# A change to a kernel

A Trainium2 kernel in Tile. Each change is traced through the code before it is run; then its result is given, and at the end why.

## The inputs

From the reference program:

~~~python
D_MODEL = 1024
BATCH = 1
SEQ = 256
DEPTH = 2
GRID_W = 64
CTX_LEN = 256
EPS = 1e-6
N_BRANCH = 3
M_HEADS = 4
M_DH = 128
M_WIDTH = M_HEADS * M_DH
M_CHUNK = 128
M_CONV = 3
M_FGATE_BIAS_LO = 3.0
M_FGATE_BIAS_HI = 6.0
A_HEADS = 8
A_NOPE = 64
A_ROPE = 32
A_VDIM = 64
A_QRANK = 384
A_KVRANK = 256
A_WIDTH = A_HEADS * A_VDIM
ATT_SCALE = (A_NOPE + A_ROPE) ** -0.5
Q_BLOCK = 128
ROPE_THETA = 10000.0
G_GROUPS = 4
G_CHUNK = 128
G_WIDTH = 512
G_DG = G_WIDTH // G_GROUPS
N_GROUPS = 4
EXP_PER_GROUP = 4
N_EXPERTS = N_GROUPS * EXP_PER_GROUP
TOP_K = 2
D_EXPERT = 512
IN_SPLIT = (M_WIDTH, M_WIDTH, M_WIDTH, M_WIDTH, 4 * M_HEADS, A_QRANK, A_KVRANK, A_ROPE,
            G_WIDTH, G_WIDTH, D_MODEL, D_MODEL, D_MODEL)
D_IN = sum(IN_SPLIT)
kernel_name = 'hybrid_mlstm_mla_gmlp_hmoe_diffusion_block'
~~~

The reference program's inputs, by name, type and shape:

~~~text
x: float32 [1, 256, 1024]
c: float32 [1, 1024]
ctx: float32 [1, 256, 1024]
c_ctx: float32 [1024]
w_ada: float32 [2, 1024, 6144]
b_ada: float32 [2, 6144]
norm1: float32 [2, 1024]
norm2: float32 [2, 1024]
final_norm: float32 [1024]
w_in: float32 [2, 1024, 6832]
m_conv: float32 [2, 3, 1024]
m_gate_b: float32 [2, 16]
m_norm: float32 [2, 512]
a_qnorm: float32 [2, 384]
a_wuq: float32 [2, 384, 768]
a_kvnorm: float32 [2, 256]
a_wukv: float32 [2, 256, 1024]
g_ws: float32 [2, 4, 128, 128]
g_bs: float32 [2, 4, 128]
g_vnorm: float32 [2, 512]
w_pa: float32 [2, 512, 1024]
w_pb: float32 [2, 512, 1024]
w_pc: float32 [2, 512, 1024]
w_out: float32 [2, 1024, 1024]
r_group: float32 [2, 1024, 4]
r_group_b: float32 [2, 4]
r_expert: float32 [2, 1024, 16]
r_expert_b: float32 [2, 16]
e_w1: float32 [2, 16, 1024, 512]
e_w3: float32 [2, 16, 1024, 512]
e_w2: float32 [2, 16, 512, 1024]
~~~

## The kernel

This version passes the check below. Parts that the changes do not touch are left out, as marked.

~~~python
from contextlib import ExitStack
import numpy as np
import concourse.bass as bass
import concourse.tile as tile
from concourse import mybir
from concourse.bass import ds
from concourse.masks import make_identity
from concourse._compat import with_exitstack
F32 = mybir.dt.float32
F32R = mybir.dt.float32r
BF16 = mybir.dt.bfloat16
I32 = mybir.dt.int32
# ... lines 13 to 17 left out
P = 128
D = 1024
KT = 8
TC = 256
# ... lines 22 to 29 left out
SEGS = ((0, 0, TC), (1, TC, T))
C_BADA, C_N1, C_N2, C_CONV, C_QN, C_KVN, C_MN, C_GVN, C_MGB, C_FN, NVEC = 0, 48, 56, 64, 88, 91, 93, 97, 101, 102, 110
O_MQ, O_MK, O_MV, O_MO, O_MG, O_AQ, O_AKV, O_AKR, O_GU, O_GV, O_BRA, O_BRB, O_BRC = (
    0, 512, 1024, 1536, 2048, 2064, 2448, 2704, 2736, 3248, 3760, 4784, 5808)
PRE0 = 19
HMIX = 3
POOL0 = (4,5,7,10)
GAT = (2, 1)
# ... lines 38 to 46 stand in the diff
PRE1 = 16
POST1 = 22
FIRST0 = ['b2']*4+['a']+['h']*4+['a']*2+['wa']*2+['w']*2+['h']*4+['b2']*4+['e2']*2+['t2']*4
RING0 = ['w']*2+['b2']*4+['wa']*2+['h']*8
# ... lines 51 to 61 stand in the diff
        return self.sb.tile(shape, dt, name=name or tag, tag=tag, bufs=TAGS[tag])
    def s(self, shape, dt, tag, name=None):
        return self.sp.tile(shape, dt, name=name or tag, tag=tag, bufs=SMALL.get(tag, 1))
    def mm(self):
        return self.pm.tile([P, 512], F32, name="mm", tag="mm")
    def bank(self, shape, name):
        return self.ps.tile(shape, F32, name=name, tag="sm")
def preload(g, after, func):
# ... lines 70 to 75 left out
ROWS = dict(a=4, b2=1, cz=1, t2=1, e2=1)
def unit_rows(tag):
    return ROWS.get(tag, 2)
def split_from(g, hi, lo, src, eng=None):
    g.nc.scalar.activation(hi, src, AF.Copy)
    (eng or g.nc.vector).tensor_tensor(lo, src, hi.bitcast(F32), op=ALU.subtract)
class Pipe:
    def __init__(self, g, tags, look, hl_tags):
        self.g, self.tags, self.look, self.hl_tags = g, tags, look, hl_tags
        self.units, self.items, self.raws, self.ready = [], [], {}, []
        self.single, self.half, self.loaded = False, None, 0
        self.pos = self.hl_i = self.pool = self.ahead = 0
    def add(self, key, parts, kt, nk, kind=""):
# ... lines 89 to 91 left out
        self.units.append((tag, [p[kt * P:(kt + nk) * P] for p in parts], nk))
        step = 2 if kind != "raw" else nk
        for o in range(0, nk, step):
            self.items.append((key, kt + o, min(step, nk - o), u, o, kind))
        return nk
    def add_matrix(self, key, parts, K, kind=""):
        kt = 0
        while kt < K:
            kt += self.add(key, parts, kt, K - kt, kind)
    def load(self, n):
        while self.loaded < min(n, len(self.units)):
            self.load_unit(self.loaded)
            self.loaded += 1
    def load_unit(self, u):
        g = self.g
        if u in self.raws:
            return
        tag, parts, nk = self.units[u]
        if tag == "x":
            o = 4 * (u % 2)
            raw = g.xT[:, o:o + 4, 0:TC].rearrange("p (r c) f -> p r c f", c=2)
            for c in range(2):
                g.nc.sync.dma_start(raw[:, 0:nk, c, :], parts[0][:, c * TC:(c + 1) * TC].rearrange("(k p) f -> p k f", p=P))
            self.raws[u] = (raw, 512)
            return
        if tag == "ah":
            if self.half is None:
                self.half = g.t([P, 2, 2, 512], F32, "a", "wraw")
                raw = self.half[:, 0]
            else:
                raw, self.half = self.half[:, 1], None
        else:
            raw = g.t([P, unit_rows(tag), 512], F32, tag, "wraw")
        off = 0
        for src in parts:
            w = src.shape[-1]
            g.nc.sync.dma_start(raw[:, 0:nk, off:off + w], src.rearrange("(k p) f -> p k f", p=P))
            off += w
        self.raws[u] = (raw, off)
    def fill(self, n):
        g = self.g
        while len(self.ready) < min(n, len(self.items)):
            _, _, nk, u, o, kind = self.items[len(self.ready)]
            self.load(u + 1 + self.ahead)
            raw, w = self.raws[u]
            if kind == "raw":
                self.ready.append(raw)
# ... lines 139 to 142 left out
            else:
                hi, lo = g.t([P, 2, 512], F32R, "wh", "whi"), g.t([P, 2, 512], F32R, "wl", "wlo")
            self.hl_i += 1
            if kind == "kv":
                for kk in range(nk):
                    split_from(g, hi[:, kk, :].rearrange("p (s h c) -> p h s c", s=2, c=64),
                               lo[:, kk, :].rearrange("p (s h c) -> p h s c", s=2, c=64),
                               raw[:, o + kk, :].rearrange("p (h s c) -> p h s c", s=2, c=64))
            else:
                eng = g.nc.gpsimd if self.pool and self.hl_i in self.pool else None
                n = 1 if self.single else nk
                for i in range(0, nk, n):
                    split_from(g, hi[:, i:i + n, 0:w], lo[:, i:i + n, 0:w], raw[:, o + i:o + i + n, 0:w], eng)
            self.ready.append((hi, lo))
# ... lines 157 to 166 left out
    def matrix(self, key, K):
        kt = 0
        while kt < K:
# ... lines 170 to 173 left out
            if self.g.ticking:
                tick(self.g)
# ... lines 176 to 178 left out
def fm_group(g, key, K, nch, rhs, ncols, evac):
    ps = [g.mm() for _ in range(nch)]
    for kt, nk, (hi, lo) in g.pipe.matrix(key, K):
# ... lines 182 to 188 left out
def tm_group(g, key, K, tiles, lhs, evac):
    ps = [g.mm() for _ in tiles]
    for kt, nk, (hi, lo) in g.pipe.matrix(key, K):
# ... lines 192 to 197 left out
def ada_load(g, l, col, w, k0, nk, tag):
    per = {"a": 8, "wa": 4, "h": 4}[tag] * 256 // w
    res = []
    for k in range(k0, k0 + nk, per):
        raw = g.t([P, per, w], F32, tag, "adw")
        g.nc.sync.dma_start(raw, g.w_ada[l][k * P:(k + per) * P, col:col + w].rearrange("(k p) f -> p k f", p=P))
        res += [raw[:, i, :] for i in range(per)]
    return res
class Ada:
    def __init__(self, g, l, pieces, w=512):
        self.g, self.l, self.pieces, self.w = g, l, pieces, w
        self.k = 0
    def left(self):
        return 2 * len(self.pieces) - self.k // 4
    def load(self, tag, ahead=0):
        k = self.k + 4 * ahead
        return ada_load(self.g, self.l, self.pieces[k // KT] * self.w, self.w, k % KT, 4, tag)
    def step(self, raws=None, hold=False):
        g = self.g
        nc, l, n, w = g.nc, self.l, len(self.pieces), self.w
        if raws is None:
            raws = self.load("wa")
        if self.k == 0:
            self.ps = g.bank([P, w], "adps")
        for raw in raws:
            j, k = self.k // KT, self.k % KT
            r = 32 * (k % 4)
            nc.tensor.matmul(self.ps[r:r + 32, :], g.sc62[:, k, 30 - 2 * j:62 - 2 * j], raw,
                             start=(j == 0 and k < 4), stop=(j == n - 1 and k >= 4))
            self.k += 1
        if not self.left() and not hold:
            self.finish()
    def finish(self):
        g = self.g
        nc, l, n, w = g.nc, self.l, len(self.pieces), self.w
        nch = w // P
        ev = g.t([P, 512], F32, "t2", "ev")[:, 0:w]
        nc.scalar.activation(ev, self.ps, AF.Copy)
        po = g.bank([P, nch, 32], "adpo")
        for c in range(nch):
            nc.tensor.matmul(po[:, c, 0:2 * n], ev[:, c * P:(c + 1) * P], g.lsel[:, 0:2 * n], start=True, stop=True)
        i = 0
        while i < n:
            m = i
            while m + 1 < n and self.pieces[m + 1] == self.pieces[m] + 1:
                m += 1
            a, b = nch * self.pieces[i], nch * (self.pieces[m] + 1)
            nc.vector.tensor_tensor(g.ada[l][:, a:b, :].rearrange("p (j c) s -> p c j s", c=nch),
                                    po[:, :, 2 * i:2 * m + 2].rearrange("p c (j s) -> p c j s", s=2),
# ... lines 247 to 259 stand in the diff
def norm_sums(g, xcols, width, dve_busy=False, ss=None):
    nc = g.nc
    n = len(xcols)
    ss = g.bank([P, 512], "ss") if ss is None else ss
    for i in range(n):
        sq = g.t([P, 512], F32, "t2", "sq")
        if i % 2 == 0 or dve_busy:
            nc.scalar.activation(sq[:, 0:width], xcols[i], AF.Square)
# ... lines 268 to 272 left out
def token_rstd(g, ss, ng, nt, dim, pt):
    nc = g.nc
    sp = g.t([P, 512], F32, "t2", "sp")
# ... lines 276 to 279 left out
    g.last = nc.scalar.activation(rs[:, 0:nt], pt[:, 0:nt], AF.Sqrt, scale=1.0 / dim, bias=g.eps)
    nc.vector.reciprocal(rs[:, 0:nt], rs[:, 0:nt])
    return rs
def norm_rstd(g, xcols, width, dim, ss=None, between=None):
# ... lines 284 to 290 left out
    for i in range(nt):
        nc.tensor.matmul(rr[:, i * P:(i + 1) * P], rs[:, i:i + 1].to_broadcast([P, P]), g.ident, start=True, stop=True)
    return rr
def modulation(g, l, which, A):
    nc = g.nc
    sh, sc, nv = (0, 8, C_N1) if which == 1 else (24, 32, C_N2)
    def scale(k, n):
        nc.vector.scalar_tensor_tensor(A[:, k:k + n, :], g.ada[l][:, sc + k:sc + k + n, :], 1.0,
                                       g.vec[l][:, nv + k:nv + k + n, None].to_broadcast([P, n, 2]), op0=ALU.add, op1=ALU.mult)
    return A, lambda k, s: g.ada[l][:, sh + k, s:s + 1], scale
def norm_mixer(g, l, between=None, then=None):
    nc = g.nc
    rr = norm_rstd(g, [g.xT[:, k, :] for k in range(KT)], T, D, g.ss, between)
# ... lines 304 to 306 left out
    A, B, scale = modulation(g, l, 1, g.s([P, KT, 2], F32, "A"))
    def chunk(k):
        if k % 2 == 0:
            scale(k, 2)
        u = g.t([P, 512], F32, "t2", "u")
        if l and k % HMIX:
            nc.vector.tensor_tensor(u, g.xT[:, k, :], rr, op=ALU.mult)
            for s, a, b in SEGS:
                nc.scalar.activation(u[:, a:b], u[:, a:b], AF.Identity, scale=A[:, k, s:s + 1], bias=B(k, s))
            split_from(g, g.h[k][:, 0, :], g.h[k][:, 1, :], u)
            return
        for s, a, b in SEGS:
            nc.vector.scalar_tensor_tensor(u[:, a:b], g.xT[:, k, a:b], A[:, k, s:s + 1], rr[:, a:b], op0=ALU.mult, op1=ALU.mult)
# ... lines 320 to 326 left out
def rotate(g, dst, src):
# ... lines 328 to 330 left out
    t2 = g.s([P, 256], F32, "rt")
    nc.vector.tensor_tensor(t2[R_LO, :], src[R_HI, :], g.rope[R_HI, 1, :], op=ALU.mult)
    nc.vector.tensor_tensor(dst, t1[R_LO, :], t2[R_LO, :], op=ALU.add)
def attention_proj(g, l):
    nc = g.nc
    w = g.w_in[l]
# ... lines 337 to 340 left out
    def ev1(c, ps):
        if c < 3:
            nc.scalar.activation(aqr[:, c, 0:wq], ps, AF.Copy)
# ... lines 344 to 348 left out
    fm_group(g, "akv", KT, 2, lambda k, c: h_cols(g, k, 0, T), [T, T],
             lambda c, ps: nc.scalar.activation(akr[:, c, :], ps, AF.Copy))
    def normed(raw, rr, n, width, col):
# ... lines 352 to 354 left out
        else:
            hi, lo = [g.t([P, n, width], F32R, "a", "nhl") for _ in range(2)]
        for c in range(n):
            u = g.t([P, 512], F32, "t2", "u")
            nc.vector.scalar_tensor_tensor(u[:, 0:width], raw[:, c, 0:width], g.vec[l][:, col + c:col + c + 1],
# ... lines 360 to 369 left out
    if l == 0:
        qt_ = [g.t([P, 4, 512], F32, "a", "qT") for _ in range(2)]
# ... lines 372 to 376 left out
    def uq(gi):
        def evq(c, ps):
            if c < 2:
                for i in range(2):
                    nc.scalar.activation(qT(gi * 4 + 2 * c + i)[0:64, 0:wq], ps[i * 64:(i + 1) * 64], AF.Copy)
                return
            for i in range(4 if lc else 0):
                nc.scalar.activation(qT(gi * 4 + i)[R_LO, 0:lc], ps[i * 32:(i + 1) * 32, 0:lc], AF.Copy)
            nc.vector.tensor_tensor(rs, ps[:, lc:wq], g.rope[:, 1, :], op=ALU.mult)
            nc.vector.tensor_tensor(rc, ps[:, lc:wq], g.rope[:, 0, :], op=ALU.mult)
        rs, rc = [g.s([P, 256], F32, "rt") for _ in range(2)]
# ... lines 388 to 396 left out
    kt_ = [g.t([P, 4, 512], F32, "a", "kT") for _ in range(2)]
    kT = lambda h: kt_[h // 4][:, h % 4, :]
    va = g.t([P, 4, 512], F32, "a", "va")
    def ukv(gi):
        _, _, (hi, lo) = g.pipe.next(("ukv", gi))
        psk = [g.mm() for _ in range(2)]
# ... lines 403 to 406 left out
        for c in range(2):
            for s in range(2):
                nc.scalar.activation(kt_[gi][0:64, c * 2 + s, :], psk[c][s * 64:(s + 1) * 64, :], AF.Copy)
# ... lines 410 to 417 left out
    for kt in kt_:
        nc.gpsimd.tensor_copy(kt[R_LO, :, :], g.gkr[R_LO, None, :].to_broadcast([32, 4, 512]))
# ... lines 420 to 429 left out
def attention(g, l, hp, qT, kT, va, yb):
# ... lines 431 to 433 left out
    for qt in range(q0, 4):
# ... lines 435 to 438 left out
        for h in (2 * hp, 2 * hp + 1):
# ... lines 440 to 442 left out
            nc.vector.tensor_reduce(mx, sc[:, 0:w], axis=AX.X, op=ALU.max)
            nm = g.s([P, 1], F32, "mx", "nm")
            nc.vector.tensor_scalar(nm, mx, -ASC, None, op0=ALU.mult)
            pr = g.t([P, 512], F32, "e1", "pr")
            rs = g.s([P, 1], F32, "ars")
            last = nc.scalar.activation(pr[:, 0:w], sc[:, 0:w], AF.Exp, scale=ASC, bias=nm, accum_out=rs)
# ... lines 449 to 466 left out
def mlstm_gates(g, l):
# ... lines 468 to 482 left out
    e2 = g.s([P, 4, 2, 4], F32, "ge", "ge2")
    nc.scalar.activation(e2, e, AF.Exp, scale=-1.0)
    e3 = g.s([P, 4, 2, 4], F32, "ge", "ge3")
    nc.scalar.activation(e3, e2, AF.Ln, bias=1.0)
# ... lines 487 to 557 left out
def conv_half(g, l, which):
# ... lines 559 to 562 left out
    def evac(c, ps):
        col = C_CONV + which * 4 + c
        wt = lambda tap: g.vec[l][:, col + 8 * tap:col + 8 * tap + 1]
        z = y[:, c, lo_t:T]
        nc.scalar.activation(z, ps, AF.Copy, scale=wt(1))
# ... lines 568 to 599 left out
def mlstm(g, l, gates, qc, kc, ktok, v1):
# ... lines 601 to 608 left out
    for j in range(4):
        for d in range(2):
# ... lines 611 to 613 left out
            if j < 3:
                kw = g.t([P, NH, 129], F32, "b2", "kw")
                nc.vector.tensor_tensor(kw, v1[:, t], ee[:, 2, j, d, :, None].to_broadcast([P, NH, 129]), op=ALU.mult)
                Cn = g.t([P, NH, 129], F32, "b2", "C")
                for hp in range(2):
                    pc = g.bank([P, 2, 129], "pc")
                    for h in (0, 1):
                        hh = hp * 2 + h
                        nc.tensor.matmul(pc[:, h, :], ktok[:, t, hh * P:(hh + 1) * P], kw[:, hh, :], start=True, stop=True)
                    if j == 0:
                        nc.scalar.activation(Cn[:, hp * 2:hp * 2 + 2, :], pc, AF.Copy)
                    else:
                        for h in (0, 1):
                            hh = hp * 2 + h
                            nc.vector.scalar_tensor_tensor(Cn[:, hh, :], Cst[d][:, hh, :], ee[:, 3, j, d, hh:hh + 1], pc[:, h, :], op0=ALU.mult, op1=ALU.add)
            if need_out:
                if t not in ST:
# ... lines 631 to 633 left out
                    ST[t] = g.t([P, NH, P], F32, "cz", "ST")
                    nc.scalar.activation(ST[t], ps, AF.Copy)
                pw = g.bank([P, NH, P], "pw")
                for h in range(NH):
                    r = d * 4 + h
                    nc.tensor.matmul(pw[:, h, :], g.identb, g.mask[d], start=True, stop=False)
                    nc.tensor.matmul(pw[:, h, :], g.lselb[0:96, r:r + 1].to_broadcast([96, P]), nM[:, j, :], start=False, stop=True)
                W = g.t([P, NH, P], F32, "e1", "W")
                for h in range(NH):
                    last = nc.scalar.activation(W[:, h, :], pw[:, h, :], AF.Exp, bias=a_[:, j, d, h:h + 1])
                PT = g.t([P, NH, P], F32, "e1", "PT")
                nc.vector.tensor_tensor(PT, ST[t], W, op=ALU.mult)
                nd = g.t([P, NH, 129], F32, "b2", "nd")
                for hp in range(2):
                    hsl = slice(hp * 2, hp * 2 + 2)
                    if j > 0:
# ... lines 650 to 652 left out
                        nc.vector.tensor_tensor(nd[:, hsl, :], pi, ee[:, 1, j, d, hsl, None].to_broadcast([P, 2, 129]), op=ALU.mult)
# ... lines 654 to 664 left out
                if t not in done:
                    nc.vector.tensor_tensor(hs[:, t], nd[:, :, 0:128], dn[:, :, None].to_broadcast([P, NH, P]), op=ALU.mult)
                    done.add(t)
                else:
                    hb = g.t([P, NH, P], F32, "e2", "hb")
                    nc.vector.tensor_tensor(hb, nd[:, :, 0:128], dn[:, :, None].to_broadcast([P, NH, P]), op=ALU.mult)
# ... lines 671 to 676 left out
def gate_proj(g, l):
    nc = g.nc
    w = g.w_in[l]
# ... lines 680 to 682 left out
    for off in (O_MO, O_GV):
        dst = g.t([P, 4, 512], F32, "a", "gp")
        tm_group(g, ("gp", off), KT, tiles, lambda k, t: h_cols(g, k, t * P, (t + 1) * P),
                 lambda t, ps, dst=dst: nc.scalar.activation(dst[:, t, :], ps, AF.Copy))
        res.append(dst)
    gu = g.t([P, 4, 512], F32, "a", "gu")
    fm_group(g, "gu", KT, 4, lambda k, c: h_cols(g, k, lo_t, T), [T - lo_t] * 4,
             lambda c, ps: nc.scalar.activation(gu[:, c, lo_t:T], ps, AF.Copy))
    return res[0], res[1], gu
def group_squares(g, ms, src, tiles, eng=None):
    nc = g.nc
    for t in tiles:
        sq = g.t([P, 4, P], F32, "t2", "sqg")
        v = src(t)
        (eng or nc.vector).tensor_tensor(sq, v, v, op=ALU.mult)
        nc.vector.tensor_reduce(ms[:, t, :], sq, axis=AX.X, op=ALU.add)
def gmlp(g, l, gv, gu, ms, after):
# ... lines 700 to 702 left out
    gws = g.t([P, 4, P], F32, "t2", "gws")
    nc.gpsimd.dma_start(gws, g.gws_d[l])
    gbs = g.t([P, 4, P], F32, "t2", "gbs")
    nc.gpsimd.dma_start(gbs, g.gbs_d[l:l + 1].to_broadcast([P, 4, P]))
# ... lines 707 to 712 left out
    with g.tc.issue_after(last.ins):
        last = nc.scalar.activation(sl, sl, AF.Sqrt, scale=1.0 / P, bias=g.eps)
    nc.vector.reciprocal(sl, sl)
    ms = ms[:, 0]
    def gated():
        yc = g.t([P, 4, 512], F32, "a", "yc")
        for t in tiles:
            v = grp(t)
            nc.vector.tensor_tensor(v, v, ms[:, t, :, None].to_broadcast([P, 4, P]), op=ALU.mult)
            ps = g.bank([P, 4, P], "pg")
            for c in range(4):
                nc.tensor.matmul(ps[:, c, :], v[:, c, :], gws[:, c, :], start=True, stop=True)
            y = g.t([P, 4, P], F32, "t2", "yg")
            ts_ = slice(t * P, (t + 1) * P)
            for c in range(4):
                nc.vector.scalar_tensor_tensor(y[:, c, :], ps[:, c, :], g.vec[l][:, C_GVN + c:C_GVN + c + 1], gbs[:, c, :], op0=ALU.mult, op1=ALU.add)
# ... lines 729 to 731 left out
def mlstm_out(g, l, hs, smo, ms, after):
# ... lines 733 to 737 left out
    for t in tiles:
        y = g.t([P, NH, P], F32, "t2", "ym")
        nc.vector.tensor_tensor(y, hs[:, t], ms[:, t, :, None].to_broadcast([P, NH, P]), op=ALU.mult)
        nc.vector.tensor_tensor(y, y, smo[:, t, :].rearrange("p (h c) -> p h c", c=P), op=ALU.mult)
        pt = g.bank([P, 4, P], "pt")
        for c in range(4):
            nc.tensor.transpose(pt[:, c, :], y[:, c, :], g.ident)
        for c in range(4):
            nc.scalar.activation(ya[:, c, t * P:(t + 1) * P], pt[:, c, :], AF.Copy, scale=g.vec[l][:, C_MN + c:C_MN + c + 1])
    return ya
def hi_lo(g, wd, name):
    if wd == T:
        return [g.t([P, 4, T], F32R, "a", name) for _ in range(2)]
    t = g.t([P, 2, 4, wd], F32R, "a", name)
    return t[:, 0], t[:, 1]
def branch(g, l, off, yx, y, mode, yHL=None, between=None):
# ... lines 754 to 759 left out
    for half in range(2):
        sg = [None] * 4
        def ev(c, ps, half=half):
            sg[c] = g.t([P, 512], F32, "b2", "sg")
# ... lines 764 to 770 left out
        def ev2(c, ps, half=half):
            dst = y[half][:, c, 0:wd]
            if mode == 0:
                nc.vector.tensor_tensor(dst, ps, sg[c][:, 0:wd], op=ALU.mult)
            else:
                t = g.t([P, 512], F32, "cz", "bt")
                nc.vector.tensor_tensor(t[:, 0:wd], ps, sg[c][:, 0:wd], op=ALU.mult)
                if mode == 1:
                    nc.vector.tensor_tensor(dst, dst, t[:, 0:wd], op=ALU.add)
                else:
                    nc.vector.tensor_tensor(t[:, 0:wd], dst, t[:, 0:wd], op=ALU.add)
# ... lines 782 to 785 left out
def mixer_seq(g, l):
    w = g.w_in[l]
    cols = lambda m, a, n=512: m[:, a:a + n]
    seq = [("aq", [cols(w, O_AQ, 384), g.w_gk[l]], KT, ""), ("akv", [cols(w, O_AKV, 256)], KT, "")]
# ... lines 790 to 792 left out
    for i in range(2):
        seq += [(("uq", i), [cols(g.w_uq2[l], i * 384, 384)], 3, ""), (("ukv", i), [cols(g.a_wukv[l], i * 512)], 2, "kv")]
# ... lines 795 to 797 left out
    seq += [(("gp", o), [cols(w, o)], KT, "") for o in (O_MO, O_GV)] + [("gu", [cols(w, O_GU)], KT, "")]
    for off, wp in ((O_BRB, g.w_pb), (O_BRC, g.w_pc), (O_BRA, g.w_pa)):
        for half in range(2):
            o = off + half * 512
            seq += [(("br", o), [cols(w, o)], KT, ""), (("pr", o), [cols(wp[l], half * 512)], 4, "")]
    seq += [(("out", i), [cols(g.w_out[l], i * 512)], KT, "") for i in range(2)]
    return seq
def mixer(g, l):
# ... lines 806 to 812 stand in the diff
        for i in range(4):
            for gi in (i, 4 + i):
# ... lines 815 to 830 stand in the diff
            b = Ada(g, 0, (i, 4 + i), 256)
            for gi in b.pieces:
                b.step(raws[gi], True)
            return b
        first = []
        chunk = norm_mixer(g, l, lambda: first.append(modulate(0)), lambda: first[0].finish())
        def pair(i):
            if i:
                modulate(i).finish()
            chunk(2 * i)
            chunk(2 * i + 1)
        pair(0)
        pair(1)
        g.first = [(lambda i=i: pair(i)) for i in range(2, 4)]
    else:
# ... lines 846 to 857 stand in the diff
    group_squares(g, ms[:, 1], lambda t: hs[:, t], out_tiles(l), nc.gpsimd)
    gated, last = gmlp(g, l, gv, gu, ms, last)
    wd = T if l == 0 else TC
    y = []
    def room():
        if l == 0:
            y.append(g.t([P, 4, T], F32, "a", "y"))
        elif not y:
# ... lines 866 to 874 left out
            ys[O_BRA] = mlstm_out(g, l, hs, smo, ms[:, 1], last)
    def early1(p):
        for u in EARLY1[p]:
            g.st.load_unit(u)
    if l:
        g.st = stream_pairs(g)
    branch(g, l, O_BRB, yb, y, 0, between=between)
    if l:
# ... lines 883 to 888 stand in the diff
    if l == 0:
        for k in range(0, KT, 2):
            nc.sync.dma_start(g.xT[:, k:k + 2, :], g.x_t[:, k:k + 2, :])
    branch(g, l, O_BRA, ys[O_BRA], y, 2, yHL)
    if l == 0:
        g.router = router_prep(g, l)
    else:
        early1(6)
    if l == 0:
        z = g.t([P, 512], F32, "cz", "zeros")
        nc.gpsimd.memset(z, 0.0)
        for i in range(4):
            nc.gpsimd.dma_start(g.fsum[i * P:(i + 1) * P, :].rearrange("p (q f) -> p q f", q=2), z[:, None, :].to_broadcast([P, 2, 512]))
    lo_t = 0 if l == 0 else TC
    wd = T - lo_t
    segs = [s for s in SEGS if s[1] >= lo_t]
    for half in range(2):
        def ev(c, ps, half=half):
            j = half * 4 + c
            for s, x0, x1 in segs:
                nc.vector.scalar_tensor_tensor(g.xT[:, j, x0:x1], ps[:, x0 - lo_t:x1 - lo_t], g.ada[l][:, 16 + j, s:s + 1],
                                               g.xT[:, j, x0:x1], op0=ALU.mult, op1=ALU.add)
        fm_group(g, ("out", half), KT, 4,
# ... lines 912 to 918 stand in the diff
    e = g.s([P, 4] + shape[2:], F32, tag)[:, 0:shape[1]]
    w4 = g.w4[:, None, :] if n == 1 else g.w4[:, None, None, :]
    nc.vector.tensor_tensor(e, v, vmax.to_broadcast(shape), op=ALU.is_equal)
    nc.vector.tensor_tensor(e, e, w4.to_broadcast(shape), op=ALU.mult)
    m = g.s([P, 4] + shape[2:-1] + [1], F32, tag + "m")[:, 0:shape[1]]
    nc.vector.tensor_reduce(m, e, axis=AX.X, op=ALU.max)
    nc.vector.tensor_tensor(o, e, m.to_broadcast(shape), op=ALU.is_equal)
def router_prep(g, l):
    nc = g.nc
    segs = SEGS if l == 0 else SEGS[1:]
    rw = g.t([P, KT, 32], F32, "b2", "rw")
    nc.gpsimd.dma_start(rw, g.rw_d[l])
    A, B, scale = modulation(g, l, 2, g.cp.tile([P, KT, 2], F32, name="A2", tag="A2"))
    scale(0, KT)
    rwa = g.t([P, 2, KT, 32], F32, "b2", "rwa")
    for s, _, _ in segs:
        nc.vector.tensor_tensor(rwa[:, s], rw, A[:, :, s:s + 1].to_broadcast([P, KT, 32]), op=ALU.mult)
    pB = g.bank([P, 2], "pB")
    for k in range(KT):
        q = 32 * (k % 4)
        nc.tensor.matmul(pB[q:q + 32, :], rw[:, k, :], g.ada[l][:, 24 + k, :], start=(k < 4), stop=(k >= 4))
# ... lines 940 to 942 left out
    for s in range(2):
        nc.tensor.matmul(pcB[:, s, :], evB[:, s:s + 1].to_broadcast([P, P]), g.lsel, start=True, stop=True)
    cb = g.cp.tile([P, 2, 32], F32, name="cb", tag="cb")
    nc.vector.tensor_tensor(cb, pcB, g.rb[l][:, None, :].to_broadcast([P, 2, 32]), op=ALU.add)
    diag = {}
    ns = len(segs)
    tiles = [g.t([P, 4, P], F32, tag, "diag") for tag in ("e1", "e1", "e2", "e2")[0:2 * ns]]
    for k in range(KT):
        for j, (s, _, _) in enumerate(segs):
            o = k * ns + j
            diag[k, s] = tiles[o // 4][:, o % 4, :]
            nc.gpsimd.tensor_scalar(diag[k, s], g.ident, A[:, k, s:s + 1], None, op0=ALU.mult)
    pb = g.bank([P, P], "pbr")
    nc.tensor.matmul(pb[0:16, :], g.ada[l][:, 24:32, :].rearrange("p a b -> p (a b)"), g.ident, start=True, stop=True)
    br = g.s([16, P], F32, "r8", "br")
    nc.scalar.activation(br, pb[0:16, :], AF.Copy)
    nc.gpsimd.dma_start(g.brd[l], br)
    if l == 0:
        rows = g.t([P, 2, D], F32, "a", "shift")
        rows = {s: [rows[:, s, q * 512:(q + 1) * 512] for q in range(2)] for s in range(2)}
    else:
        rows = {1: [g.t([P, 512], F32, "e2", "shift") for _ in range(2)]}
    for s in rows:
        for q in range(2):
            nc.gpsimd.dma_start(rows[s][q].rearrange("p (k f) -> p k f", f=P),
                                g.brd[l].rearrange("(k s) f -> s k f", s=2)[s:s + 1, q * 4:q * 4 + 4, :].to_broadcast([P, 4, P]))
    return rwa, cb, diag, rows
def route(g, l):
# ... lines 971 to 976 left out
    if l == 0:
        r.xg = [g.t([P, 2, D], F32, "a", "xg") for _ in range(2)]
        for t in r.xg:
            nc.gpsimd.memset(t, 0.0)
    rwa, cb, diag, rows = g.router
# ... lines 982 to 984 left out
    def turned(q):
        res = []
        for i in range(nt):
# ... lines 988 to 991 left out
            res.append(pt.rearrange("p c f -> p (c f)"))
# ... lines 993 to 998 left out
    rs = token_rstd(g, ss, 4, nt, D, g.mm())
# ... lines 1000 to 1002 left out
    le = g.t([P, 512], F32, "t2", "le")
    nc.scalar.activation(le[:, 0:Tm], pl[:, 0:Tm], AF.Copy)
# ... lines 1005 to 1013 left out
    for q in range(2):
        f = slice(q * 512, (q + 1) * 512)
        for i in range(nt):
            h = r.tok[:, i, f] if l else g.t([P, 512], F32, "b2", "htok")
            if WHO[l][q * nt + i] == "1":
                nc.scalar.activation(h, pts[i], AF.Copy, scale=rs[:, i:i + 1])
                nc.gpsimd.tensor_tensor(h, h, rows[seg(i)][q], op=ALU.add)
            else:
                nc.vector.scalar_tensor_tensor(h, pts[i], rs[:, i:i + 1], rows[seg(i)][q], op0=ALU.mult, op1=ALU.add)
# ... lines 1023 to 1031 left out
    sm4 = lambda name, *d: g.s([P, 4] + list(d), F32, name)[:, 0:nt]
    v1 = sm4("v1m", 4, 1)
    nc.vector.tensor_reduce(v1, el, axis=AX.X, op=ALU.max)
    gm = sm4("gm", 1)
    nc.vector.tensor_reduce(gm, gl, axis=AX.X, op=ALU.max)
# ... lines 1037 to 1040 left out
    e2 = sm4("e2r", 4, 4)
    nc.vector.scalar_tensor_tensor(e2, o[0], -3.0e38, el, op0=ALU.mult, op1=ALU.add)
    v2 = sm4("v2m", 4, 1)
    nc.vector.tensor_reduce(v2, e2, axis=AX.X, op=ALU.max)
    first_argmax(g, o[1], e2, v2, s44, "eq")
    r.Ek = Ek = sm("Ek", [P, 2, 4, 4, 4])
    for k in range(2):
        nc.vector.tensor_tensor(Ek[:, k, 0:nt], o[k], sel[:, :, :, None].to_broadcast(s44), op=ALU.mult)
# ... lines 1049 to 1061 left out
    def weights():
# ... lines 1063 to 1065 left out
        nc.vector.tensor_reduce(mc, rk[:, nt, :], axis=AX.X, op=ALU.max)
# ... lines 1067 to 1069 left out
        nc.vector.tensor_tensor(gd[:, :, 0:4], gl, gm.to_broadcast(s4), op=ALU.subtract)
# ... lines 1071 to 1073 left out
        nc.vector.tensor_reduce(gd[:, :, 4:5], d, axis=AX.X, op=ALU.add)
# ... lines 1075 to 1077 left out
        nc.vector.tensor_reduce(gs, ge[:, :, 0:4], axis=AX.X, op=ALU.add)
# ... lines 1079 to 1086 left out
        for k, dst in ((0, r.wE), (1, w2)):
            nc.vector.tensor_tensor(dst, Ek[:, k, 0:nt].rearrange("p t a b -> p t (a b)"), pw[:, :, k:k + 1].to_broadcast([P, nt, 16]), op=ALU.mult)
# ... lines 1089 to 1091 left out
def overflow_tokens(g, r, i, x):
    nc = g.nc
    for q in range(2):
# ... lines 1095 to 1100 left out
        for c in range(4):
            nc.tensor.transpose(pt[:, c, :], row[:, c * P:(c + 1) * P], g.ident)
        nc.scalar.activation(x[q], pt, AF.Copy)
def overflow_expert(g, l, x, e, put):
    nc = g.nc
    def product(ps, lhs, wsrc, K, cols):
        for k in range(K):
            raw = g.s([P, 512], F32, "ow")
# ... lines 1109 to 1123 left out
        py = g.mm()
        product(py, lambda k: gt[:, k, :], g.e_w2, 4, slice(q * 512, (q + 1) * 512))
        put(q, py)
def overflow(g, l, r, cap, put_tile):
    nc = g.nc
    nt = r.nt
    wt = g.s([P, 4, 16], F32, "ovw")
# ... lines 1131 to 1145 left out
def moe_rows(g, r, st, cap=P):
# ... lines 1147 to 1261 left out
    for e in range(NE):
# ... lines 1263 to 1285 left out
        if e == OVER0:
            cnt = nc.values_load(r.mci[0:1, 0:1], min_val=0, max_val=T)
            with g.tc.If(cnt > cap):
                def put(i, acc):
                    for q in range(2):
                        rows = g.fsum[i * P:(i + 1) * P, q * 512:(q + 1) * 512]
# ... lines 1292 to 1315 left out
def moe_chip(g, r, st, cap=64):
# ... lines 1317 to 1322 left out
    def prep(gi):
        oh = g.t([P, 2, 2, P], F32, "e1", "oh2")
# ... lines 1325 to 1330 left out
        x = g.t([P, KT, P], F32, "wh", "x1")
        for q in range(2):
# ... lines 1333 to 1337 left out
            if q == 0:
                nc.scalar.activation(x[:, 0:4, :], pt, AF.Copy)
# ... lines 1340 to 1342 left out
    def weights(oh):
        pc = g.bank([P, 2, P], "pcw")
        for i in range(nt):
            nc.tensor.transpose(pc[:, i, :], oh[:, 1, i, :], g.ident)
        sw = g.s([P, 1], F32, "sw1")
        nc.vector.tensor_reduce(sw, pc.rearrange("p a b -> p (a b)"), axis=AX.X, op=ALU.max)
        C = g.t([P, 2 * P], F32R, "e2", "C")
        nc.vector.tensor_scalar(C, pc.rearrange("p a b -> p (a b)"), 0.0, None, op0=ALU.is_gt)
# ... lines 1351 to 1353 left out
    def second(gi, G, sw, C):
# ... lines 1355 to 1358 left out
        for c in range(4):
            nc.tensor.transpose(pt[:, c, :], G[:, c * P:(c + 1) * P], g.ident)
        gt = g.t([P, 4, P], F32, "b2", "gt")
        nc.scalar.activation(gt, pt, AF.Copy)
        yh = g.t([P, D], F32R, "wl", "yh")
        yl = [None if whole(gi, q) else g.t([P, 512], F32R, "cz", "yl") for q in range(2)]
        for q in range(2):
            py = g.bank([P, 512], "py")
            for kt, nk, raws in paired(st, ("y", gi, q), 4):
                for kk in range(nk):
                    k = kt + kk
                    for s in range(2):
                        hs = slice(s * cap, (s + 1) * cap)
                        nc.tensor.matmul(py[hs, :], gt[:, k, hs], raws[s][:, kk, :], start=(k == 0), stop=(k == 3))
            f = slice(q * 512, (q + 1) * 512)
            if whole(gi, q):
                yw = g.t([P, 512], F32, "cz", "yw")
                nc.scalar.activation(yw, py, AF.Copy, scale=sw)
                continue
            nc.scalar.activation(yh[:, f], py, AF.Copy, scale=sw)
            nc.vector.scalar_tensor_tensor(yl[q], py, sw, yh[:, f].bitcast(F32), op0=ALU.mult, op1=ALU.subtract)
        for q in range(4):
# ... lines 1381 to 1391 left out
            for c in range(2):
                k = q * 2 + c
                to_x(k, pf[:, c, :])
                sq = g.t([P, 512], F32, "t2", "sq")
# ... lines 1396 to 1398 left out
    def to_x(k, f):
        x = g.xT[:, k, TC:T]
        nc.vector.scalar_tensor_tensor(x, f, g.ada[1][:, 40 + k, 1:2], x, op0=ALU.mult, op1=ALU.add)
# ... lines 1402 to 1405 left out
    for gi in range(n):
        x, oh = xs.pop(gi)
        ph = [g.mm() for _ in range(2)]
        for w in range(2):
# ... lines 1410 to 1413 left out
            for kt, nk, raws in paired(st, ("h", gi, w), KT):
                for kk in range(nk):
                    k = kt + kk
                    for s in range(2):
                        hs = slice(s * cap, (s + 1) * cap)
                        nc.tensor.matmul(ph[w][hs, :], x[:, k, hs], raws[s][:, kk, :], start=(k == 0), stop=(k == KT - 1))
        G = g.t([P, 512], F32, "b2", "G")
# ... lines 1421 to 1424 left out
        if gi == 1:
            cnt = nc.values_load(r.mci[0:1, 0:1], min_val=0, max_val=T)
            with g.tc.If(cnt > cap):
                def put(i, acc):
                    for q in range(2):
                        pt = g.bank([P, 4, P], "pt")
                        for c in range(4):
                            nc.tensor.transpose(pt[:, c, :], acc[q][:, c * P:(c + 1) * P], g.ident)
# ... lines 1433 to 1438 left out
    ss = [g.mm()[:, 0:1] for _ in range(nt)]
    second(*pend)
    return ss
def paired(st, key, K):
    kt = 0
    while kt < K:
# ... lines 1445 to 1449 left out
def stream_rows(g):
    n0 = len(FIRST0)
    st = Pipe(g, lambda i: FIRST0[i] if i < n0 else RING0[(i - n0) % len(RING0)], 3, ["w", "a"])
# ... lines 1453 to 1456 left out
    for e in range(NE):
        at = [0, 0]
        while min(at) < KT:
# ... lines 1460 to 1465 left out
def stream_pairs(g):
    n0 = len(FIRST1)
    st = Pipe(g, lambda i: FIRST1[i // 2] if i < 2 * n0 else RING1[(i // 2 - n0) % len(RING1)], 0, [])
    st.ahead = 8
    def add(key, srcs, K, most=4):
        kt = 0
        while kt < K:
            for s in range(2):
                nk = st.add(key + (s,), [srcs[s]], kt, min(most, K - kt), "raw")
            kt += nk
    def ys(gi):
        for q in range(2):
            last = gi == NE // 2 - 1 and q == 1
            add(("y", gi, q), [w2_view(g, 1, 2 * gi + s, q) for s in range(2)], 4, 1 if last else 4)
    for gi in range(NE // 2):
        for w, src in enumerate((g.e_w1, g.e_w3)):
            add(("h", gi, w), [src[1, 2 * gi + s] for s in range(2)], KT)
        if gi:
            ys(gi - 1)
# ... lines 1485 to 1496 stand in the diff
    g.gws_d, g.gbs_d, g.rw_d = gws, gbs, rw
    g.cp = cp = ctx.enter_context(tc.tile_pool(name="cp", bufs=1))
    g.sb = ctx.enter_context(tc.tile_pool(name="sb", bufs=1))
    g.pm = ctx.enter_context(tc.tile_pool(name="pm", bufs=4, space=PSUM))
    g.ps = ctx.enter_context(tc.tile_pool(name="ps", bufs=4, space=PSUM))
    dp = ctx.enter_context(tc.tile_pool(name="dp", bufs=1, space=DRAM))
    g.ticking = False
    g.first = []
    g.ss = None
    def const(name, shape, src=None, dt=F32, eng=None):
        t = cp.tile(shape, dt, name=name, tag=name)
        if src is not None:
# ... lines 1509 to 1515 stand in the diff
        nc.sync.dma_start(g.xT[:, k:k + 4, :], x_t[:, k:k + 4, :])
    preload(g, nc.scalar.activation(g.sc62[:, :, 30:32], cs, AF.Silu), AF.Sqrt)
    g.vec = [const("vec0", [P, NVEC], vecs[0])]
    g.lsel = const("lsel", [P, 32], lsel)
    g.ident = const("ident", [P, P])
    make_identity(nc, g.ident)
    g.ones = const("ones", [P, P])
    nc.gpsimd.memset(g.ones, 1.0)
    g.eps = const("eps", [P, 1])
    nc.gpsimd.memset(g.eps, EPS)
    g.triF = const("triF", [P, P])
    nc.gpsimd.affine_select(g.triF, g.ones, [[1, P]], ALU.is_ge, 0.0, base=0, channel_multiplier=-1)
    g.triB = const("triB", [P, P])
    nc.gpsimd.affine_select(g.triB, g.ones, [[-1, P]], ALU.is_ge, 0.0, base=0, channel_multiplier=1)
    g.anti = const("anti", [P, P])
    nc.gpsimd.affine_select(g.anti, g.ones, [[1, P]], ALU.is_equal, 0.0, base=-(P - 1), channel_multiplier=1)
    g.identb = const("identb", [P, P], dt=BF16)
    nc.vector.tensor_copy(g.identb, g.ident)
    g.onesb = const("onesb", [P, P], dt=BF16)
    nc.vector.tensor_copy(g.onesb, g.ones)
    slt = g.t([P, 512], F32, "t2", "sltf")[:, 0:P]
    nc.vector.tensor_tensor(slt, g.triF, g.ident, op=ALU.subtract)
    g.slt = const("slt", [P, P], dt=BF16)
    nc.vector.tensor_copy(g.slt, slt)
    io = g.t([P, 512], F32, "t2", "iotaf")[:, 0:P]
    nc.gpsimd.iota(io, [[1, P]], base=1, channel_multiplier=0, allow_small_or_imprecise_dtypes=True)
    g.iota = const("iota", [P, P], dt=BF16)
    nc.vector.tensor_copy(g.iota, io)
    g.w4 = const("w4", [P, 4])
    nc.gpsimd.iota(g.w4, [[-1, 4]], base=4, channel_multiplier=0, allow_small_or_imprecise_dtypes=True)
    g.mask = [const(f"mask{d}", [P, P], dt=BF16) for d in range(2)]
    for m, tri in zip(g.mask, (g.triF, g.triB)):
        nc.vector.tensor_scalar(m, tri, -1.0, 1.0e30, op0=ALU.add, op1=ALU.mult)
    io = const("tokens", [P, 4])
    nc.gpsimd.iota(io, [[P, 4]], base=-256, channel_multiplier=1, allow_small_or_imprecise_dtypes=True)
    g.pln = const("pln", [P, 4, 2], dt=BF16)
    nc.vector.memset(g.pln[:, :, 1:2], -BIG)
    nc.vector.tensor_copy(g.pln[:, :, 0:1], io[:, :, None])
    g.lselb = const("lselb", [P, 32], dt=BF16)
    nc.gpsimd.tensor_copy(g.lselb, g.lsel)
    g.rb = [const(f"rb{l}", [P, 32], rb[l:l + 1, :].to_broadcast([P, 32]), eng=nc.gpsimd) for l in range(2)]
    g.rope = const("rope", [P, 2, 256], rope, eng=nc.gpsimd)
# ... lines 1558 to 1567 stand in the diff
    for u in sorted(range(PRE0), key=lambda u: FIRST0[u] in ("w", "wa")):
        st.load_unit(u)
    st.load(PRE0)
    with tc.tile_pool(name="moe0", bufs=1) as g.sp:
# ... lines 1572 to 1578 stand in the diff
    g.tok = g.t([P, 2, D], F32, "a", "ht")
    st.load(PRE1)
    with tc.tile_pool(name="moe1", bufs=1) as g.sp:
        r = route(g, 1)
        r.weights()
        st.load(POST1)
        ss = moe_chip(g, r, st)
        rr = g.bank([P, TC], "rr")
        for i, s in enumerate(ss):
            rs = g.s([P, 1], F32, "frs")
            nc.scalar.activation(rs, s, AF.Sqrt, scale=1.0 / D, bias=g.eps)
            nc.vector.reciprocal(rs, rs)
            nc.tensor.matmul(rr[:, i * P:(i + 1) * P], rs.to_broadcast([P, P]), g.ident, start=True, stop=True)
        o = g.t([P, KT, 256], F32, "a", "o")
        for k in range(KT):
            nc.vector.scalar_tensor_tensor(o[:, k, :], g.xT[:, k, TC:T], g.vec[1][:, C_FN + k:C_FN + k + 1], rr, op0=ALU.mult, op1=ALU.mult)
            if k % 2:
                nc.sync.dma_start(out[:, k - 1:k + 1, :], o[:, k - 1:k + 1, :])
def host_layout(inputs):
    f = lambda n: np.asarray(inputs[n])
    A = {}
    xa = np.concatenate([f('ctx')[0], f('x')[0]], axis=0)
    A['x_t'] = xa.T.reshape(KT, P, T).transpose(1, 0, 2)
    A['c_t'] = np.stack([f('c_ctx'), f('c')[0]], axis=-1).reshape(KT, P, 2).transpose(1, 0, 2)
    vecs = np.zeros((2, NVEC, P), np.float32)
    col = lambda a: a.reshape(2, -1, P)
    vecs[:, C_BADA:C_N1] = col(f('b_ada'))
    vecs[:, C_N1:C_N2] = col(f('norm1'))
    vecs[:, C_N2:C_CONV] = col(f('norm2'))
    vecs[:, C_CONV:C_QN] = col(f('m_conv'))
    vecs[:, C_QN:C_KVN] = col(f('a_qnorm'))
    vecs[:, C_KVN:C_MN] = col(f('a_kvnorm'))
    vecs[:, C_MN:C_GVN] = col(f('m_norm'))
    vecs[:, C_GVN:C_MGB] = col(f('g_vnorm'))
# ... lines 1613 to 1619 stand in the diff
    gk[:, :, 0:16] = w_in[:, :, O_MG:O_MG + 16]
    kr = w_in[:, :, O_AKR:O_AKR + 32]
    gk[:, :, 64:96] = kr
    gk[:, :, 96:112] = kr[:, :, 16:32]
    gk[:, :, 112:128] = kr[:, :, 0:16]
    A['w_gk'] = gk
    uq = f('a_wuq').reshape(2, 384, AH, 96)
    uq = uq.reshape(2, 384, 2, 4, 96)
    A['w_uq2'] = np.concatenate([uq[..., 0:64].reshape(2, 384, 2, 256), uq[..., 64:96].reshape(2, 384, 2, 128)], axis=-1).reshape(2, 384, 768)
    A['a_wukv'] = f('a_wukv')
    A['gws'] = f('g_ws').transpose(0, 3, 1, 2)
    A['gbs'] = f('g_bs')
    for n in ('w_pa', 'w_pb', 'w_pc', 'w_out'):
        A[n] = f(n)
    r = np.zeros((2, D, 32), np.float32)
    r[:, :, 0:4] = f('r_group')
    r[:, :, 4:20] = f('r_expert')
    A['rw'] = r.reshape(2, KT, P, 32).transpose(0, 2, 1, 3)
    rb = np.zeros((2, 32), np.float32)
    rb[:, 0:4] = f('r_group_b')
    rb[:, 4:20] = f('r_expert_b')
    A['rb'] = rb
    for n in ('e_w1', 'e_w3', 'e_w2'):
        A[n] = f(n)
    half = 16
    rows = 256 // 64
    rr = np.repeat(np.arange(rows, dtype=np.float32), 64)
    cc = np.tile(np.arange(64, dtype=np.float32), rows)
    inv = (np.float32(10000.0) ** (-np.arange(0, half, 2, dtype=np.float32) / np.float32(half))).astype(np.float32)
    ang = np.concatenate([rr[:, None] * inv, cc[:, None] * inv], axis=-1).astype(np.float32)
    co, si = np.cos(ang).T.astype(np.float32), np.sin(ang).T.astype(np.float32)
    rope = np.zeros((P, 2, 256), np.float32)
# ... lines 1652 to 1656 left out
    A['rope'] = rope
    pr = np.arange(P)
    A['lsel'] = (pr[:, None] % 32 == np.arange(32)[None, :]).astype(np.float32)
    A['swap'] = -(pr[:, None] == (pr ^ 16)[None, :]).astype(np.float32)
    return {k: np.ascontiguousarray(v) for k, v in A.items()}
_OUT = (P, KT, 256)
def from_chip(o):
    return np.ascontiguousarray(np.asarray(o).transpose(2, 1, 0)).reshape(1, 256, D)
# ... lines 1665 to 1671 stand in the diff
        args.append(nc.dram_tensor(f"in_{name}", a.shape, mybir.dt.from_np(a.dtype), kind="ExternalInput").ap())
    args.append(nc.dram_tensor("out_0", _OUT, F32, kind="ExternalOutput").ap())
    with tile.TileContext(nc) as tc:
        block_kernel(tc, *args)
    r = _run(nc, [arrays], core_ids=[0])
    return from_chip(r.results[0]["out_0"])
~~~

## The check

Each version is built for the chip and then run in the instruction-level simulator with its race detector on. The run must end, and the outputs must be finite and agree with the reference within bounds. A version can fail by a data race, a semaphore race, a deadlock, NaN or inf, wrong values, a read of memory that it has not written, or a refusal by the build. The simulator fills memory that was never written with NaN and refuses most reads of bytes that still belong to an earlier tile. Tile gives a tile its slot at its first write; tiles of one tag take their slots in the order in which the code first writes them, while other ready work may be reordered; a deadlock over slots is found when the kernel is built. The race detector takes semaphore waits and drains, with what follows from them, as order. Queue order serves between TensorE's matmuls and transposes, except in the row-tile case below; on another engine it does not order a compute instruction's write after an earlier compute instruction's read, whatever the distance. It also counts as data races, when nothing orders them, two engines on one PSUM bank and 32-partition quadrant, reads included; two matmuls from different row tiles of one tiling mode into one bank and quadrant; and two Pool instructions in which different Q7 cores both read or both write the same 16 partitions, the cores being counted from each operand's start partition. A wait on an engine's compute instruction covers its earlier compute instructions. Most reads of SBUF or PSUM bytes last written under another tensor's name are refused, padding included.

## Change 1, to the kernel above

~~~diff
--- before.py
+++ after.py
@@ -38,9 +38,6 @@
 OUT = (3, 4)
 AHEAD0 = 8
 LATE = 2
-LATER = 8
-TAIL = 5
-START1 = 8
 WHO0 = "00010011"
 WHO1 = "00100000"
 POST0 = 19
@@ -51,11 +48,10 @@
 FIRST1 = ["x"]+["h","h","h","h","w","wa","a","a","a","ah"]+["t2"]*2
 RING1 = ["h","h","h","h","w","wa","a","a","a","ah"]
 TURN = 8
-START0 = 18
 OVER0 = 4
 EARLY1 = ((0, 1), (14, 15), (16, 17), (), (), (), ())
 WHO = ("01010101", "0101")
-TAGS = dict(a=9, w=2, wa=2, wh=2, wl=2, h=8, t2=4, e1=2, e2=2, cz=2, b2=6)
+TAGS = dict(ad=2, a=9, w=2, wa=2, wh=2, wl=2, h=8, t2=4, e1=2, e2=2, cz=2, b2=6)
 SMALL = dict(r8=2, rt=2, gkr=1, mx=4, ars=4, ge=2, dn=2, oh=9, A=2, eq=2, eqm=2, tb=2, sw1=2, frs=2)
 class Ctx:
     def t(self, shape, dt, tag, name=None):
@@ -247,13 +243,36 @@
                                     g.vec[l][:, C_BADA + a:C_BADA + b].rearrange("p (j c) -> p c j", c=nch)[:, :, :, None].to_broadcast([P, nch, m + 1 - i, 2]),
                                     op=ALU.add)
             i = m + 1
+class Rows:
+    def __init__(self, g, chunks):
+        self.g, self.chunks = g, list(chunks)
+        self.raws, self.k = [], 0
+    def left(self):
+        return len(self.chunks) - self.k
+    def load(self, n):
+        g = self.g
+        while len(self.raws) < min(n, len(self.chunks)):
+            l, j, _ = self.chunks[len(self.raws)]
+            raw = g.t([P, D], F32, "ad", "adw")
+            r = (j - 16 if l == 0 else 32 + j) * P
+            g.nc.sync.dma_start(raw, g.w_adt[r:r + P, :])
+            self.raws.append(raw)
+    def step(self):
+        g = self.g
+        self.load(self.k + 2)
+        l, j, conds = self.chunks[self.k]
+        raw = self.raws[self.k]
+        for s in conds:
+            out = raw if s == conds[-1] else g.t([P, D], BF16, "t2", "prod")
+            g.nc.vector.tensor_tensor_reduce(out=out, in0=raw, in1=g.cbc[:, s, :], scale=1.0,
+                                             scalar=g.vec[l][:, C_BADA + j:C_BADA + j + 1], op0=ALU.mult, op1=ALU.add,
+                                             accum_out=g.ada[l][:, j, s:s + 1])
+        self.raws[self.k] = None
+        self.k += 1
 def tick(g, n=1):
     for _ in range(n):
-        if g.pending:
-            b = g.pending[0]
-            b.step()
-            if not b.left():
-                g.pending.pop(0)
+        if g.rows.left():
+            g.rows.step()
 def early(g):
     if g.first:
         g.first.pop(0)()
@@ -806,7 +825,7 @@
     nc = g.nc
     seq = mixer_seq(g, l)
     if l == 0:
-        g.pipe = Pipe(g, lambda i: ("w", "wa")[i % 2] if i < START0 else "w", 1, ["w"])
+        g.pipe = Pipe(g, lambda i: ("w", "wa")[i % 2], 1, ["w"])
         for m in seq:
             g.pipe.add_matrix(*m)
         raws = {}
@@ -815,16 +834,11 @@
                 raws[gi] = ada_load(g, 0, gi * 256, 256, 0, KT, "a")
             g.pipe.load(i + 1)
     else:
-        g.pipe = Pipe(g, lambda i: "w" if i < START1 else ("w", "wa")[i % 2], 1, ["w"])
+        g.pipe = Pipe(g, lambda i: ("w", "wa")[i % 2], 1, ["w"])
         for m in seq:
             g.pipe.add_matrix(*m)
-        g.pipe.load(1)
+        g.pipe.load(2)
         g.pipe.single = True
-        b = g.pending[0]
-        raws = [b.load("h", i) for i in range(TAIL)]
-        for i in range(TAIL):
-            b.step(raws[i])
-        g.pipe.load(2)
     g.h = [g.t([P, 2, T], F32R, "h") for _ in range(KT)]
     if l == 0:
         def modulate(i):
@@ -846,12 +860,10 @@
         chunk = norm_mixer(g, l)
         for k in range(KT):
             chunk(k)
-        g.ticking = True
+    g.ticking = True
     yb, gates, conv_q, last = attention_proj(g, l)
     qc, kc, ktok, v1 = conv_proj(g, l, conv_q, last)
     hs, last = mlstm(g, l, gates, qc, kc, ktok, v1)
-    if l == 0:
-        g.ticking = True
     smo, gv, gu = gate_proj(g, l)
     g.pipe.fill(g.pipe.pos + 2)
     ms = g.s([P, 2, 4, 4], F32, "ms")
@@ -883,6 +895,7 @@
         early1(0)
     branch(g, l, O_BRC, ys[O_BRC], y, 1, between=lambda p: l and early1(p))
     if l:
+        tick(g, g.rows.left())
         g.router = router_prep(g, l)
         early1(5)
     yHL = [hi_lo(g, wd, "yHL") for _ in range(2)]
@@ -912,7 +925,7 @@
                  lambda k, c: (yHL[k // 4][0][:, k % 4, 0:wd], yHL[k // 4][1][:, k % 4, 0:wd]), [wd] * 4, ev)
     g.ticking = False
     if l == 0:
-        tick(g, sum(b.left() for b in g.pending))
+        tick(g, g.rows.left())
 def first_argmax(g, o, v, vmax, shape, tag):
     nc = g.nc
     n = len(shape) - 2
@@ -1485,12 +1498,12 @@
     ys(NE // 2 - 1)
     return st
 @with_exitstack
-def block_kernel(ctx, tc, x_t, c_t, vecs, w_ada, w_in, w_gk, w_uq2, a_wukv, gws, gbs, w_pa, w_pb, w_pc, w_out,
+def block_kernel(ctx, tc, x_t, c_t, vecs, w_ada, w_adt, w_in, w_gk, w_uq2, a_wukv, gws, gbs, w_pa, w_pb, w_pc, w_out,
                  rw, rb, e_w1, e_w3, e_w2, rope, lsel, swap, out):
     nc = tc.nc
     g = Ctx()
     g.nc, g.tc = nc, tc
-    g.w_ada, g.w_in, g.w_gk, g.w_uq2, g.a_wukv = w_ada, w_in, w_gk, w_uq2, a_wukv
+    g.w_ada, g.w_adt, g.w_in, g.w_gk, g.w_uq2, g.a_wukv = w_ada, w_adt, w_in, w_gk, w_uq2, a_wukv
     g.x_t = x_t
     g.w_pa, g.w_pb, g.w_pc, g.w_out = w_pa, w_pb, w_pc, w_out
     g.e_w1, g.e_w3, g.e_w2 = e_w1, e_w3, e_w2
@@ -1509,7 +1522,7 @@
             (eng or nc.scalar).dma_start(t, src)
         return t
     cs = const("cs", [P, KT, 2], c_t, eng=nc.sync)
-    g.sc62 = const("sc62", [P, KT, 62])
+    g.sc62 = g.t([P, KT, 62], F32, "b2", "sc62")
     nc.vector.memset(g.sc62, 0.0)
     g.xT = const("xT", [P, KT, T])
     for k in range(0, KT, 4):
@@ -1558,10 +1571,22 @@
     g.swap = const("swap", [P, P], swap, eng=nc.gpsimd)
     g.vec.append(const("vec1", [P, NVEC], vecs[1], eng=nc.gpsimd))
     g.ada = [const(f"ada{l}", [P, 48, 2]) for l in range(2)]
+    nc.gpsimd.memset(g.ada[1][:, 16:48, 0:1], 0.0)
     g.brd = [dp.tile([16, P], F32, name=f"brd{l}", tag=f"brd{l}") for l in range(2)]
     g.h2d = dp.tile([512, D], F32, name="h2d", tag="h2d")
     g.fsum = dp.tile([512, D], F32, name="fsum", tag="fsum")
-    g.pending = [Ada(g, l, range(a, b)) for l, a, b in ((0, 4, 8), (0, 8, 12), (1, 0, 4), (1, 4, LATER))]
+    g.cbc = const("cbc", [P, 2, D])
+    for s in range(2):
+        for q in range(2):
+            pc = g.bank([P, 512], "pcc")
+            for c in range(4):
+                nc.tensor.matmul(pc[:, c * P:(c + 1) * P], g.sc62[:, q * 4 + c, 30 + s:31 + s].to_broadcast([P, P]), g.ident, start=True, stop=True)
+            dst = g.cbc[:, s, q * 512:(q + 1) * 512]
+            if q:
+                nc.vector.tensor_copy(dst, pc)
+            else:
+                nc.scalar.activation(dst, pc, AF.Copy)
+    g.rows = Rows(g, [(0, j, (0, 1)) for j in range(16, 48)] + [(1, j, (0, 1)) for j in range(16)])
     with tc.tile_pool(name="mx0", bufs=1) as g.sp:
         mixer(g, 0)
     st = stream_rows(g)
@@ -1572,7 +1597,7 @@
         r = route(g, 0)
         st.load(POST0)
         moe_rows(g, r, st)
-    g.pending = [Ada(g, 1, range(LATER, 12))]
+    g.rows = Rows(g, [(1, j, (1,)) for j in range(16, 48)])
     with tc.tile_pool(name="mx1", bufs=1) as g.sp:
         mixer(g, 1)
     st = g.st
@@ -1613,7 +1638,9 @@
     vecs[:, C_MGB, 0:16] = f('m_gate_b')
     vecs[:, C_FN:C_FN + 8] = f('final_norm').reshape(1, 8, P)
     A['vecs'] = vecs.transpose(0, 2, 1)
-    A['w_ada'] = f('w_ada')
+    A['w_ada'] = f('w_ada')[0:1, :, 0:2 * D]
+    wt = f('w_ada').transpose(0, 2, 1)
+    A['w_adt'] = np.concatenate([wt[0, 2 * D:], wt[1]], axis=0)
     w_in = f('w_in')
     A['w_in'] = w_in
     gk = np.zeros((2, D, P), np.float32)
@@ -1665,7 +1692,7 @@
 def kernel(**inputs):
     import concourse.bacc as _bacc
     from concourse.bass_utils import run_bass_kernel_spmd as _run
-    nc = _bacc.Bacc("TRN2", target_bir_lowering=False, num_devices=1)
+    nc = _bacc.Bacc("TRN2", target_bir_lowering=False, num_devices=1, dynamic_dma_scratch_size=2048)
     arrays, args = {}, []
     for name, a in host_layout(inputs).items():
         arrays[f"in_{name}"] = a
~~~

### Trace

1. Hunks in order.
- Constants `LATER`, `TAIL`, `START1`, `START0` are removed.
- `TAGS` gains `ad=2`: two slots of [P, 1024] fp32, 4 KiB each.
- New class `Rows`: DMA of `w_adt` rows into tag `ad`, then `tensor_tensor_reduce` on VectorE into `g.ada[l][:, j, s]`, with a bf16 scratch `prod` on tag `t2`. `tick` now steps `g.rows`.
- The mixer pipes alternate `w`/`wa` throughout. The layer-1 `TAIL` block (tag `h`) is removed.
- `g.ticking = True` moves to before `attention_proj` for both layers.
- `tick(g, g.rows.left())` is added before `router_prep` for layer 1, and replaces the flush at the end of layer 0.
- `w_adt` is a new argument. `sc62` moves from pool `cp` to tag `b2`.
- A GpSimd memset of `ada[1][:, 16:48, 0:1]`, a new const `cbc` [P, 2, 1024], and four PSUM tiles `pcc` on tag `sm`.
- The two `g.rows` lists, the host arrays, and `dynamic_dma_scratch_size=2048`.

2. Row index. `w_adt` is `wt[0, 2048:]` (4096 rows, 32 chunks) followed by `wt[1]` (48 chunks). For l=0, j=16 gives r=0 and j=47 gives chunk 31. For l=1, j=0 gives chunk 32 and j=47 gives chunk 79, the last of 80. Partition p of chunk j is output column j·128+p, matching `vecs[:, C_BADA:C_N1] = col(f('b_ada'))`. The cut `w_ada[0:1, :, 0:2*D]` must serve `ada_load(g, 0, gi * 256, 256, ...)` for gi up to 7: columns up to 2048, in bounds.

3. `cbc`. The matmul computes out[m, n] = Σ_p sc62[p, k, 30+s]·ident[p, n] = silu(c)[k·128+n, s]. With k = q·4+c it lands at column q·512 + c·128 + n, which is d = k·128+n, the free index of a `w_adt` row. Each matmul is `start=True, stop=True` on its own 128 columns, so clearing the bank's bits leaves the earlier data intact. Each `pc` has one reader, ScalarE for q=0 and VectorE for q=1. Two live PSUM tiles do not share a bank, and the reader follows all four writes. All 2×1024 columns are written before any tick.

4. `sc62` on `b2`. It takes 8·62·4 = 1984 bytes, under the 2064 of `[P, NH, 129]`, so slots do not grow. It is fully written by `nc.vector.memset(g.sc62, 0.0)` and the Silu. Its last readers are `modulate(3)` inside `pair(3)`, run from `g.first`, which the first chunks of `h` need early in layer 0. No `Ada` for layer 1 remains, so the slot is free long before `mlstm` fills `b2`.

5. Do the writes of `ada` precede their reads in trace order? A read traced before its write would be a read of memory not yet written.
- `ada[0][16:48]` are list entries 0 to 31. In the printed lines they are read in `router_prep(g, 0)` (24 to 39) and in the `out` evacuation (16 to 23).
- Ticks come from `matrix`, apparently one per item of two k-tiles. Before `router_prep`: aq 4, akv 4, uq 2+2, gp 4+4, gu 4, and three branches of 2·(4+2) = 36, which is 60 before the conv and mv matrices are counted. That exceeds 32, and even 48.
- The lines around `tick(self.g)` are left out, so the rate is not fully shown. The passing code needed 16 steps for the same columns from a later start, and the start is now earlier.
- `ada[1][0:16]` are written at the latest by `tick(g, g.rows.left())` at the end of layer 0, before `norm_mixer(g, 1)`.
- `ada[1][16:48, 1]` are written before `router_prep(g, 1)`. The `out` evacuation and `to_x` come later.

6. Column s=0 of `ada[1][16:48]`. `scale(0, KT)` reads both columns of 32 to 39, the `pB` matmul reads `ada[l][:, 24 + k, :]`, and `pbr` reads `ada[l][:, 24:32, :]`. The memset writes zeros there under the same name. For l=1, `segs = SEGS[1:]` and `rows = {1: ...}`, so the s=0 results are finite and unused in the printed lines. Layer 1's `ev` uses only segments with `s[1] >= TC`, that is s=1.

7. One `step`. For conds (0, 1): s=0 reads `raw` and writes `prod` (1024·2 = 2048 bytes, the `t2` slot size). s=1 then writes `raw` in place. That is a write after a read on VectorE, which Tile tracks from the tile's access history and orders with a wait. Both SBUF inputs and the pointer scalar start at partition 0, so the quadrant hang in the Trainium skill, page "VectorE: DVE Perf Modes", needs a split that is absent. `accum_out` is fp32 in `ada`. The bf16 tile is only the elementwise output, while the engine computes in fp32. The Trainium skill does not say whether the builder takes a bf16 `out` beside an accumulator, or that `scalar` seeds the reduction. As written, the bias seeds the sum, giving W·silu(c)+b, the value `Ada.finish` formed.

8. Slots of `ad`. Step 0 loads chunks 0 and 1. Step k loads chunk k+1, which needs the slot of chunk k−1, whose last access was traced in step k−1. At k=47, `min(49, 48)` stops loading. The second list starts after the flush, with both slots free.

9. Can `prod` close a cycle on `t2` (4 slots)? It has one writer and no reader, so it needs one free slot at each tick in layer 0. Layer 1 has conds (1,) and never allocates it.
- In `gmlp`, `gws` and `gbs` hold two slots until `gated()` ends, and that runs within the branches. `yg` and `ym` are transient and consumed by instructions traced before the next tick.
- The passing `Ada.finish` also took a `t2` tile (`ev`) from a tick, so one free slot existed at those points. The new ticks in `attention_proj` meet `sq`, `sp` and `u`, each consumed before the next `matrix` item in the printed lines.
- No printed line holds four `t2` tiles across a tick.

10. Pipe tags. `wa` no longer serves `Ada.step`, so it carries only pipe units: two `w` and two `wa` slots with look 1. Layer 1's `load(2)` takes one of each, freed when `moe_rows` ends. `EARLY1` loads stream units 0, 1 (`x`) and 14 to 17 (FIRST1[7], FIRST1[8], both `a`), so the stream takes no `wa` slot during the mixer. The removed `TAIL` block carried tile dependencies on `h` and `sm`, and dropping it frees slots.

11. Space per partition. `cbc` adds 8192 bytes, `ad` adds 8192, and `sc62` returns 1984, so +14400. The Trainium skill, page "SBUF — State Buffer", gives a 16 KiB descriptor scratch. Cutting it to 2048 returns 14336. Net growth is 64 bytes. The full total cannot be formed, since the small pools are left out.

12. Scratch of 2048 bytes. The Trainium skill, page "Debugging Trainium Hangs", names too many descriptors for the carveout on the Pool queue as a cause of hangs. The GpSimd DMAs move contiguous runs: `gbs` has at most 4 runs per partition, `rows` 4, `fsum` 2, so at most 512 runs per DMA. With 16-byte descriptors over 16 ring partitions, 2048·16/16 gives about 2048 entries. Each printed DMA fits. The DMAs of `moe_rows` are left out.

13. Weighing. No printed line yields a certain fault. The open points, in the order met, are a build refusal (the 64-byte margin, the smaller scratch, the bf16 `out`), then a `t2` slot cycle, then the meaning of `scalar`. The riskiest new access is the read of `ada[1][:, 24:40, :]` in `router_prep`, closed by the ticks, at the latest `tick(g, g.rows.left())`, and the memset of column 0. The forecast is a pass, with refusal at the build as the main alternative.

Verdict before the run: it passes the check (chance of passing: 60 in 100).

### Result

The version passed the check. It also gave the right result on a Trainium2 chip.

## Why change 1 passed

A near version read memory that it had not written, or went out of bounds:

~~~text
RuntimeError: Attempt to read data for sbuf tensor ada1_133 (id: 35) accessed memory that's partially uninitialized
~~~

From that version to this one:

~~~diff
--- before.py
+++ after.py
@@ -1572,4 +1572,5 @@
     g.vec.append(const("vec1", [P, NVEC], vecs[1], eng=nc.gpsimd))
     g.ada = [const(f"ada{l}", [P, 48, 2]) for l in range(2)]
+    nc.gpsimd.memset(g.ada[1][:, 16:48, 0:1], 0.0)
     g.brd = [dp.tile([16, P], F32, name=f"brd{l}", tag=f"brd{l}") for l in range(2)]
     g.h2d = dp.tile([512, D], F32, name="h2d", tag="h2d")
~~~

The weakest place is the narrowed list for layer 1: `g.rows = Rows(g, [(1, j, (1,)) for j in range(16, 48)])`. `Rows.step` writes only `accum_out=g.ada[l][:, j, s:s + 1]`, so column 0 of chunks 16 to 47 of `ada1` gets no value from it.

`router_prep` still reads both columns: `scale(0, KT)` takes `g.ada[l][:, sc + k:sc + k + n, :]` (chunks 32 to 39), the `pB` matmul takes `g.ada[l][:, 24 + k, :]`, and `pbr` takes `g.ada[l][:, 24:32, :]`. These reads stand in the earlier kernel too, where `Ada.finish` wrote `g.ada[l][:, a:b, :]`, both columns.

The rule comes from the check: most reads of bytes never written are refused, even if the result goes unused. `nc.gpsimd.memset(g.ada[1][:, 16:48, 0:1], 0.0)` writes those 32 entries per partition under the same name. With `segs = SEGS[1:]` and `rows = {1: ...}`, the printed lines read only column 1 of `ada1` afterwards. The ticks, with `tick(g, g.rows.left())` before `router_prep` as a safeguard, complete that column.

The near version lacks only the memset and stops on `ada1_133`, "partially uninitialized": column 1 written, column 0 not. The message names no instruction; `scale(0, KT)` is likely the first, being traced first. That version on a chip: not run.

The trace in hindsight. Step 6 decided it: it named the three readers of column 0 and closed them with the memset; step 13 picked that read as the riskiest. One detail of step 4 is wrong: `pair(3)` makes chunks 6 and 7 of `h`, the last ones and not the first; its conclusion stands. The recounts hold: 80 chunks, 1984 bytes, 60 ticks, +14400 against 14336, net 64.

Steps 5 (tick rate), 6 (the use of `cb[:, 0]`, which still carries column 0), 9 (`t2` holders), 11 (space total) and 12 (`moe_rows` DMAs) rested on left-out lines; step 7 guessed that `scalar` seeds the sum, step 12 guessed the ring capacity. The build and the simulator run settle the space, the bf16 `out`, the `t2` cycle and the seed; the correct chip run settles the 2048-byte scratch for these inputs.

To carry over. When a change makes a producer write only part of a tile (here one column of two), list every reader of that tile and compare its slice with the written part. Most full-width reads whose extra results go unused still need a write under the same name first.
